# A change to a kernel

A Trainium2 kernel in Tile for eight cores. Each change is traced through the code before it is run; then its result is given, and at the end why.

## The inputs

From the reference program:

~~~python
D_MODEL = 1024
BATCH = 1
SEQ = 1024
DEPTH = 1
PLE_DIM = 256
CONV_HEADS = 8
CONV_HEAD_DIM = 64
CONV_WIDTH = CONV_HEADS * CONV_HEAD_DIM
CONV_K = 3
MLA_HEADS = 8
Q_LORA = 256
KV_LORA = 128
QK_NOPE = 64
QK_ROPE = 32
V_HEAD = 64
MLA_WIDTH = MLA_HEADS * V_HEAD
D_MIX = CONV_WIDTH + MLA_WIDTH
D_IN = 3 * CONV_WIDTH + Q_LORA + KV_LORA + QK_ROPE
D_FF = 2816
FFN_CONV_K = 3
Q_BLOCK = 128
ROPE_THETA = 10000.0
EPS = 1e-6
kernel_name = "hybrid_shortconv_mla_convffn_ple"
_first_inputs = setup_float32
_narrow_inputs = setup_float32
~~~

The reference program's inputs, by name, type and shape, before any split over the cores:

~~~text
x: bfloat16 [1, 1024, 1024]
p: bfloat16 [1, 1, 1024, 256]
norm_mix_g: bfloat16 [1, 1024]
w_in: bfloat16 [1, 1024, 1952]
conv_w: bfloat16 [1, 3, 512]
q_norm_g: bfloat16 [1, 256]
w_uq: bfloat16 [1, 256, 768]
kv_norm_g: bfloat16 [1, 128]
w_ukv: bfloat16 [1, 128, 1024]
w_o: bfloat16 [1, 1024, 1024]
norm_ffn_g: bfloat16 [1, 1024]
w_up: bfloat16 [1, 1024, 5632]
ffn_conv_w: bfloat16 [1, 3, 5632]
ffn_conv_b: bfloat16 [1, 5632]
w_down: bfloat16 [1, 2816, 1024]
ple_norm_g: bfloat16 [1, 1024]
w_ple_gate: bfloat16 [1, 1024, 1024]
w_ple_proj: bfloat16 [1, 256, 1024]
final_norm_g: bfloat16 [1024]
~~~

## The kernel

This version passes the check below. Parts that the changes do not touch are left out, as marked.

~~~python
import ml_dtypes
import numpy as np
import concourse.bass as bass
import concourse.tile as tile
from concourse import mybir
from concourse.libnrt import CoreAddress, get_dma_mask_from_physical, logical_to_physical_core_id
BF = mybir.dt.bfloat16
F32 = mybir.dt.float32
ALU = mybir.AluOpType
ACTF = mybir.ActivationFunctionType
AX = mybir.AxisListType
G8 = [list(range(8))]
D = 1024
T = 128
NH = 8
EPS = 1e-6
DFF = 2816
PW = DFF // 4
FW = 384
def input_shard_spec():
    sh = ("core_a", "core_b", "hbm")
    return {"p": (None, None, sh, None)}
def kernel(tc, ins, outs):
# ... lines 24 to 26 left out
    E = mybir.EngineType
# ... lines 28 to 32 left out
    cos, sin = np.cos(ang), np.sin(ang)
    tbl = np.concatenate([cos, cos, -sin, sin], axis=1).astype(np.float32)
    tbl_d = nc.inline_tensor(tbl, name="ropetbl")
    hm = np.ones((8, 128, 2), dtype=np.float32)
    hm[0, :, 0] = 0.0
    hm[7, :, 1] = 0.0
# ... lines 39 to 47 left out
    with ExitStack() as es:
# ... lines 49 to 51 left out
        def after(i, j):
            tc.add_manual_dep(i.ins, j.ins.name, mybir.DependencyInfo(mybir.DependencyClass.Sync, mybir.DependencyReason.DATA),
                              reason="keep the DMA engines free for the exchange")
        nc.scalar.preload_act_table_set("natural_log_exp_and_others")
        wlat = wts.tile([128, 8, 416], BF, name="wlat")
        nc.scalar.dma_start(out=wlat[:, 0:2, :], in_=w_in[:, 0:2, 1536:1952])
        X = act.tile([128, D], BF, name="X")
        nc.sync.dma_start(out=X[:], in_=x[0, bass.ds(pid * T, T), :])
        ident = cst.tile([128, 128], BF, name="ident")
# ... lines 61 to 63 left out
        rows = cst.tile([8, 128], BF, name="rows")
        nc.scalar.dma_start(out=rows[0:8, :], in_=ins["norm_mix_g"][0].rearrange("(a b) -> a b", b=128))
        tb = cst.tile([128, 64], F32, name="tb")
        nc.sync.dma_start(out=tb[:], in_=tbl_d[bass.ds(pid * T, T), :])
        rows1 = cst.tile([16, 128], BF, name="rows1")
# ... lines 69 to 71 left out
        wukv = wts.tile([128, 1024], BF, name="wukv")
        nc.sync.dma_start(out=wukv[:], in_=ins["w_ukv"][0])
        wuq = wts.tile([128, 2, 768], BF, name="wuq")
        nc.sync.dma_start(out=wuq[:], in_=ins["w_uq"][0].rearrange("(kt k) n -> k kt n", k=128))
        hmk = cst.tile([128, 2], F32, name="hmk")
        late = []
        def big(nm):
            return wts.tile([128, 2048], BF, tag="big", bufs=16, name=nm)
        rows2 = cst.tile([16, 128], BF, name="rows2")
        frow = cst.tile([4, 2 * FW], BF, name="frow")
        emk = cst.tile([128, 2], F32, name="emk")
        P_t = act.tile([128, 256], BF, name="P_t")
# ... lines 84 to 92 left out
        def small():
            if smalls:
                o, i_ = smalls.pop(0)
                late.append(nc.sync.dma_start(out=o, in_=i_))
        wcv = []
        for jh in range(2):
            vs = [None] * 3
            for i in (0, 2, 1):
# ... lines 101 to 103 left out
                if jh == 0 and i == 0:
                    XH = act.tile([2, D], BF, name="XH", tag="fct", bufs=4)
                    nc.sync.dma_start(out=XH[0:1, :], in_=x[0, bass.ds((pid * T + 1023) % 1024, 1), :])
                    nc.sync.dma_start(out=XH[1:2, :], in_=x[0, bass.ds((pid * T + 128) % 1024, 1), :])
                    nc.sync.dma_start(out=hmk[:], in_=hm_d[bass.ds(pid, 1), :, :].rearrange("o a b -> (o a) b"))
                if jh == 0 and i == 2:
                    wcv02 = dm
# ... lines 111 to 125 left out
        wup = wts.tile([128, 8, 2 * FW], BF, name="wup")
# ... lines 127 to 129 left out
        wpp = wts.tile([128, 2, D], BF, name="wpp")
# ... lines 131 to 134 left out
        def w_gate(a, b):
            for i in range(a, b):
                v = big(f"wg{i}")[:].rearrange("k (kt n) -> k kt n", kt=2)
                (late, late, late5, late5)[i].append(nc.sync.dma_start(out=v, in_=w_gt[:, i * 2:(i + 1) * 2, :]))
                wg.extend([v[:, 0, :], v[:, 1, :]])
        w_gate(0, 2)
        gfin = wts.tile([128, D], BF, name="gfin")
        late.append(nc.sync.dma_start(out=gfin[:], in_=ins["final_norm_g"].rearrange("(o n) -> o n", o=1).broadcast_to([128, D])))
        wd = []
        w_down = ins["w_down"][0].rearrange("(p q) n -> q p n", q=PW)
# ... lines 145 to 167 left out
        mhalf = cst.tile([128, 2], F32, name="mhalf")
        nc.gpsimd.memset(mhalf[:], -0.5)
        def rstd_of(ms, n=128, nm="", add=None):
            r = act.tile([n, 1], F32, name="rstd" + nm)
            if add is not None:
                me = act.tile([n, 1], F32, name="mse" + nm)
                nc.gpsimd.tensor_scalar(out=me[:], in0=ms, scalar1=add, scalar2=None, op0=ALU.add)
                ms = me[:]
            nc.gpsimd.tensor_tensor(out=r[:], in0=ms, in1=mhalf[0:n, 0:1], op=ALU.pow)
            return r
        def rstd_act(ms, add, nm):
            r = act.tile([128, 1], F32, name="rstd" + nm)
            if add is None:
                nc.scalar.activation(r[:], ms, ACTF.Ln)
            else:
                nc.scalar.activation(r[:], ms, ACTF.Ln, bias=add)
            nc.scalar.activation(r[:], r[:], ACTF.Exp, scale=-0.5)
            return r
        junk = act.tile([128, D], BF, name="junk")
        KH = [(0, 2), (2, 4), (4, 8)]
        kTh = [act.tile([98, 8, b - a, T], BF, name=f"kT{a}") for a, b in KH]
        kOf = [(i, h - a) for i, (a, b) in enumerate(KH) for h in range(a, b)]
        vA = act.tile([128, 8, 520], BF, name="vA")
        qT = act.tile([98, 8, T], BF, name="qT")
        yT = act.tile([128, 8, T], BF, name="yT")
        x2 = act.tile([128, D], F32, name="x2")
        wtmp = cst.tile([128, 1], F32, name="wtmp")
        pj = act.tile([128, D], F32, name="pj")
        ALL = {E.PE, E.DVE, E.Activation}
        SC = 96.0 ** -0.5
        zz = act.tile([128, 512], BF, name="zz", tag="pt", bufs=4)
        nc.gpsimd.memset(zz[:], 0.0)
        ones = act.tile([128, 128], F32, name="ones")
        nc.gpsimd.memset(ones[:], 1.0)
        kO = act.tile([98, 8, T], BF, name="kO", tag="kO")
        nc.gpsimd.memset(kO[96:98, :, :], 1.0)
        vO = act.tile([128, 8, 65], BF, name="vO")
        nc.gpsimd.memset(vO[:, :, 64:65], 1.0)
        kvs = ExitStack()
        cc = kvs.enter_context(tc.collective(replica_groups=G8, shared_outs=[k[:] for k in kTh] + [vA[:]], sems=4))
        wu8 = wukv[:].rearrange("l (h c) -> l h c", h=8)
        wq8 = wuq[:].rearrange("l k (h c) -> l k h c", h=8)
        with tc.psum_pool(name="ps1", bufs=1) as ps, tc.manual_schedule(engines=ALL | {E.Pool}):
            def tpose(dst, src, n=128):
                nc.tensor.transpose(dst, src, ident[0:n, 0:n])
            gv = cst.tile([128, 40], F32, name="gv")
            fcw = cst.tile([128, 6, 4], F32, name="fcw")
            vp = ps.tile([128, 40], BF, name="vp", tag="tp", bufs=2)
            lp = ps.tile([128, 512], F32, name="mm", bufs=5)
            k4 = ps.tile([96, 4, 128], F32, name="k4")
            def spin(n, w=390):
                for _ in range(n):
                    nc.tensor.matmul(k4[:].rearrange("a b c -> a (b c)")[:, 0:w], zz[:, 0:96], zz[:, 0:w], start=True, stop=True)
            spin(6)
            tpose(vp[:, 0:8], rows[0:8, :], 8)
            hT = act.tile([128, 8, 128], BF, name="hT", tag="H")
            hTn = act.tile([128, 8, 130], BF, name="hTn")
            hpA = ps.tile([128, 5, 128], BF, name="tp", bufs=2)
            hpB = ps.tile([128, 3, 128], BF, name="tp", bufs=2)
            ms = act.tile([128, 2], F32, name="ms")
            nc.vector.tensor_tensor_reduce(out=junk[:, 0:512], in0=X[:, 0:512], in1=X[:, 0:512], scale=1.0 / D, scalar=EPS,
                                           op0=ALU.mult, op1=ALU.add, accum_out=ms[:, 0:1])
            nc.scalar.activation(junk[:, 512:1024], X[:, 512:1024], ACTF.Square, scale=float(D) ** -0.5, accum_out=ms[:, 1:2])
            nc.scalar.copy(gv[:, 0:8], vp[:, 0:8])
            msx = act.tile([128, 1], F32, name="msx")
            nc.gpsimd.tensor_tensor(out=msx[:], in0=ms[:, 0:1], in1=ms[:, 1:2], op=ALU.add)
            rs = rstd_of(msx[:], nm="x")
            emx = act.tile([128, 1], F32, name="emx")
            nc.gpsimd.tensor_scalar(out=emx[:], in0=msx[:], scalar1=EPS, scalar2=None, op0=ALU.mult)
            for kt in range(8):
                tpose((hpA[:, kt, :] if kt < 5 else hpB[:, kt - 5, :]), X[:, kt * 128:(kt + 1) * 128])
            for a, b in ((0, 3), (3, 5)):
                nc.vector.tensor_tensor(out=hT[:, a:b, :], in0=hpA[:, a:b, :],
                                        in1=gv[:, a:b].unsqueeze(2).broadcast_to([128, b - a, 128]), op=ALU.mult)
            for kt in range(5, 8):
                nc.scalar.activation(hT[:, kt, :], hpB[:, kt - 5, :], ACTF.Copy, scale=gv[:, kt:kt + 1])
            def rstd_lat(m, nm):
                return rstd_act(m, emx[:], nm)
            spin(2)
            for kt in range(8):
                nc.tensor.matmul(lp[:, 256:416], hT[:, kt, :], wlat[:, kt, 256:416], start=kt == 0, stop=kt == 7)
            dgx = act.tile([128, 128], F32, name="dgx")
            nc.scalar.activation(dgx[:], ident[:], ACTF.Copy, scale=rs[:])
            lq = ps.tile([128, 512], F32, name="mm", bufs=5)
            for kt in range(8):
                nc.tensor.matmul(lq[:, 0:256], hT[:, kt, :], wlat[:, kt, 0:256], start=kt == 0, stop=kt == 7)
            rbp = ps.tile([128, 128], F32, name="mm", bufs=5)
            nc.tensor.matmul(rbp[:], ones[:], dgx[:], start=True, stop=True)
            rb = act.tile([128, 128], F32, name="rb")
            mk = act.tile([128, 1], F32, name="mk")
            nc.scalar.activation(junk[:, 0:128], lp[:, 256:384], ACTF.Square, scale=128.0 ** -0.5, accum_out=mk[:])
            rk = rstd_lat(mk[:], "k")
            mq = act.tile([128, 1], F32, name="mq")
            nc.scalar.activation(junk[:, 128:384], lq[:, 0:256], ACTF.Square, scale=1.0 / 16, accum_out=mq[:])
            rq = rstd_lat(mq[:], "q")
            vp = ps.tile([128, 40], BF, name="vp", tag="tp", bufs=2)
            tpose(vp[:, 0:15], rows1[0:15, :], 15)
            tbr = cst.tile([128, 64], F32, name="tbr")
            nc.vector.tensor_scalar(out=tbr[:], in0=tb[:], scalar1=rs[:], scalar2=None, op0=ALU.mult)
            def rope(dst, src, h, nm, tb=tb, mid=lambda: None):
                t1 = act.tile([128, h, 32], F32, name="rt1" + nm, tag="fct" if h > 1 else "rt1", bufs=4 if h > 1 else 1)
                t2 = act.tile([128, h, 32], F32, name="rt2" + nm, tag="fct" if h > 1 else "rt2", bufs=4 if h > 1 else 1)
                nc.vector.tensor_tensor(out=t1[:], in0=src, in1=tb[:, 0:32].unsqueeze(1).broadcast_to([128, h, 32]), op=ALU.mult)
                nc.vector.tensor_tensor(out=t2[:, :, 0:16], in0=src[:, :, 16:32],
                                        in1=tb[:, 32:48].unsqueeze(1).broadcast_to([128, h, 16]), op=ALU.mult)
                nc.vector.tensor_tensor(out=t2[:, :, 16:32], in0=src[:, :, 0:16],
                                        in1=tb[:, 48:64].unsqueeze(1).broadcast_to([128, h, 16]), op=ALU.mult)
                mid()
                nc.vector.tensor_tensor(out=dst, in0=t1[:], in1=t2[:], op=ALU.add)
            krt = act.tile([128, 1, 32], BF, name="krt")
            cN = act.tile([128, 128], BF, name="cN")
            cp = ps.tile([128, 128], BF, name="tp", bufs=2)
            def norm_c():
                nc.vector.tensor_scalar(out=cN[:], in0=lp[:, 256:384], scalar1=rk[:], scalar2=None, op0=ALU.mult)
                nc.vector.tensor_copy(gv[:, 8:23], vp[:, 0:15])
                tpose(cp[:], cN[:])
            rope(krt[:], lp[:, 384:416].rearrange("a (h b) -> a h b", h=1), 1, "k", tbr, norm_c)
            kps = []
            for h0, h1 in ((0, 2), (2, 4)):
                kp = ps.tile([96, h1 - h0, 128], F32, name="mm", bufs=5)
                nc.tensor.matmul(kp[64:96], krt[:, 0, :], ident[:].unsqueeze(1).broadcast_to([128, h1 - h0, 128]), start=True, stop=True)
                kps.append(kp)
            def hTn_(eng, a, b):
                eng.tensor_tensor(out=hTn[:, a:b, 1:129], in0=hT[:, a:b, :],
                                  in1=rb[:].unsqueeze(1).broadcast_to([128, b - a, 128]), op=ALU.mult)
            hsq = act.tile([128, 8, 2], F32, name="hsq")
            hht = act.tile([128, 8, 2], F32, name="hht")
            spin(1)
            qN = act.tile([128, 256], BF, name="qN")
            nc.vector.tensor_scalar(out=qN[:], in0=lq[:, 0:256], scalar1=rq[:], scalar2=None, op0=ALU.mult)
            def conv_mm(j, i, dst):
                for kt in range(8):
                    nc.tensor.matmul(dst, wcv[j // 2][i][:, kt, (j % 2) * 128:(j % 2 + 1) * 128], hTn[:, kt, :], start=kt == 0, stop=kt == 7)
            xss = {}
            def conv_sb(j, ct, a=0, b=3):
                if a == 0:
                    xss[j] = act.tile([128, 3, 130], F32, name="xs", bufs=2)
                nc.scalar.copy(xss[j][:, a:b, :], ct)
            def conv_ops(j):
                xs = xss[j]
                u = act.tile([128, 130], F32, name="u", bufs=2)
                t = act.tile([128, 128], F32, name="cvt", bufs=2)
                t2 = [act.tile([128, 128], F32, name="cvt2", bufs=2) for _ in range(2)]
                def tap(k, dst):
                    return lambda: nc.gpsimd.tensor_scalar(out=dst[:], in0=u[:, k:k + 128], scalar1=gv[:, 11 + 4 * k + j:12 + 4 * k + j],
                                                           scalar2=None, op0=ALU.mult)
                def add(k):
                    return lambda: nc.gpsimd.tensor_tensor(out=t[:], in0=t[:], in1=t2[k][:], op=ALU.add)
                return [lambda: nc.gpsimd.tensor_tensor(out=u[:], in0=xs[:, 0, :], in1=xs[:, 1, :], op=ALU.mult),
                        tap(0, t), tap(1, t2[0]), tap(2, t2[1]), add(0), add(1),
                        lambda: nc.gpsimd.tensor_tensor(out=yT[:, j, :], in0=xs[:, 2, 1:129], in1=t[:], op=ALU.mult)]
            def conv_dve(j):
                xs = xss[j]
                u = act.tile([128, 130], F32, name="u", bufs=2)
                nc.vector.tensor_tensor(out=u[:], in0=xs[:, 0, :], in1=xs[:, 1, :], op=ALU.mult)
                t = act.tile([128, 128], F32, name="cvt", bufs=2)
                nc.vector.tensor_scalar(out=t[:], in0=u[:, 0:128], scalar1=gv[:, 11 + j:12 + j], scalar2=None, op0=ALU.mult)
                for k in (1, 2):
                    nc.vector.scalar_tensor_tensor(out=t[:], in0=u[:, k:k + 128], scalar=gv[:, 11 + 4 * k + j:12 + 4 * k + j], in1=t[:],
                                                   op0=ALU.mult, op1=ALU.add)
                nc.vector.tensor_tensor(out=yT[:, j, :], in0=xs[:, 2, 1:129], in1=t[:], op=ALU.mult)
            def ksend(i):
                a, b = KH[i]
                return cc.remote_dma_broadcast_einops(
                    kTh[i][:].rearrange("d r h t -> d r (h t)"), kO[:, a:b, :].rearrange("d h t -> d (h t)"),
                    remote_sem=cc.sems[i], repeat="R p f -> S p R f")
            cT = act.tile([128, 128], BF, name="cT")
            nc.scalar.activation(cT[:], cp[:], ACTF.Copy, scale=gv[:, 8:9])
            nc.scalar.copy(rb[:], rbp[:])
            hTn_(nc.gpsimd, 5, 8)
            for i, h0 in enumerate((0, 2)):
                for h in (h0, h0 + 1):
                    nc.tensor.matmul(kps[i][0:64, h - h0, :], wu8[:, h, 0:64], cT[:], start=True, stop=True)
            qp = ps.tile([128, 2, 128], BF, name="tp", bufs=2)
            qnT = act.tile([128, 2, 128], BF, name="qnT")
            for k in range(2):
                tpose(qp[:, k, :], qN[:, k * 128:(k + 1) * 128])
            nc.tensor.matmul(k4[64:96], krt[:, 0, :], ident[:].unsqueeze(1).broadcast_to([128, 4, 128]), start=True, stop=True)
            for h in range(4, 8):
                nc.tensor.matmul(k4[0:64, h - 4, :], wu8[:, h, 0:64], cT[:], start=True, stop=True)
            nc.vector.tensor_tensor(out=qnT[:], in0=qp[:], in1=gv[:, 9:11].unsqueeze(2).broadcast_to([128, 2, 128]), op=ALU.mult)
            nc.scalar.copy(kO[0:96, 0:2, :], kps[0][:])
            inc = [ksend(0)]
            after(wcv02, nc.scalar.copy(kO[0:96, 2:4, :], kps[1][:]))
            inc.append(ksend(1))
            nc.scalar.copy(kO[0:96, 4:8, :], k4[:])
            hhp = ps.tile([128, 8, 2], BF, name="hhp", tag="tp", bufs=2)
            for kt in range(8):
                tpose(hhp[:, kt, :], XH[:, kt * 128:(kt + 1) * 128], 2)
            nc.vector.tensor_copy(hht[:], hhp[:])
            nc.vector.tensor_tensor(out=hsq[:], in0=hht[:], in1=hht[:], op=ALU.mult)
            nc.vector.tensor_tensor(out=hht[:], in0=hht[:], in1=gv[:, 0:8].unsqueeze(2).broadcast_to([128, 8, 2]), op=ALU.mult)
            ssp = ps.tile([128, 8, 2], F32, name="ssp", tag="tp", bufs=2)
            nc.tensor.matmul(ssp[:], ones[:], hsq[:], start=True, stop=True)
            msh = act.tile([128, 2], F32, name="msh")
            nc.vector.tensor_reduce(out=msh[:], in_=ssp[:].rearrange("p k h -> p h k"), axis=AX.X, op=ALU.add)
            rh = act.tile([128, 2], F32, name="rh")
            nc.gpsimd.tensor_scalar(out=rh[:], in0=msh[:], scalar1=1.0 / D, scalar2=EPS, op0=ALU.mult, op1=ALU.add)
            nc.gpsimd.tensor_tensor(out=rh[:], in0=rh[:], in1=mhalf[:], op=ALU.pow)
            nc.gpsimd.tensor_tensor(out=rh[:], in0=rh[:], in1=hmk[:], op=ALU.mult)
            inc.append(ksend(2))
            trig = cc.last_trigger
            rp = ps.tile([128, 8, 32], F32, name="mm", bufs=5)
            for k in range(2):
                nc.tensor.matmul(rp[:], qnT[:, k, :], wq8[:, k, :, 64:96], start=k == 0, stop=k == 1)
            qps = [ps.tile([96, 2, 128], F32, name="mm", bufs=5)]
            def qp_(i):
                for h in (2 * i, 2 * i + 1):
                    for k in range(2):
                        nc.tensor.matmul(qps[i][0:64, h % 2, :], wq8[:, k, h, 0:64], qnT[:, k, :], start=k == 0, stop=k == 1)
            def qr_(i):
                for h in (2 * i, 2 * i + 1):
                    nc.tensor.matmul(qps[i][64:96, h % 2, :], qrt[:, h, :], ident[:], start=True, stop=True)
            qrt = act.tile([128, 8, 32], BF, name="qrt")
            rope(qrt[:, 0:2], rp[:, 0:2], 2, "q0")
            qp_(0)
            vp2 = ps.tile([128, 512], F32, name="mm", bufs=5)
            nc.tensor.matmul(vp2[:], cT[:], wu8[:, :, 64:128], start=True, stop=True)
            nc.scalar.copy(vO[:, :, 0:64], vp2[:].rearrange("t (h c) -> t h c", h=8))
            hTn_(nc.gpsimd, 0, 5)
            nc.gpsimd.tensor_tensor(out=hTn[:, :, 0:130:129], in0=hht[:], in1=rh[:].unsqueeze(1).broadcast_to([128, 8, 2]), op=ALU.mult)
            incv = cc.remote_dma_broadcast_einops(vA[:], vO[:].rearrange("t h c -> t (h c)"),
                                                  remote_sem=cc.sems[3], repeat="R p f -> S p R f")
            qps += [ps.tile([96, 2, 128], F32, name="mm", bufs=5) for _ in range(3)]
            rope(qrt[:, 2:8], rp[:, 2:8], 6, "q")
            qp_(1)
            qr_(0)
            nc.scalar.copy(qT[0:96, 0:2, :], qps[0][:])
            qp_(2)
            qp_(3)
            for i in range(1, 4):
                qr_(i)
            nc.vector.tensor_copy(qT[0:96, 2:4, :], qps[1][:])
            for i in range(2, 4):
                nc.scalar.copy(qT[0:96, 2 * i:2 * i + 2, :], qps[i][:])
            with kvs:
                for dm in late:
                    after(dm, trig)
                for i, n, dst in ((0, inc[0], kTh[0][:]), (1, inc[1], kTh[1][:]), (2, inc[2], kTh[2][:]), (3, incv, vA[:])):
                    cc.wait_inc(cc.sems[i], n, acquire=[dst])
        yM = act.tile([128, 8, 64], BF, name="yM")
        x1 = act.tile([128, D], F32, name="x1")
        x1b = act.tile([128, D], BF, name="H")
        m1 = act.tile([128, 4], F32, name="m1")
        pT = act.tile([128, 2, 128], BF, name="pT")
        hfO = act.tile([128, 8, T], BF, name="hfO", tag="kO")
        hfT = act.tile([128, 64 * T], BF, name="hfT")
        HC = [(0, 1), (1, 2), (2, 4), (4, 6), (6, 8)]
        hfA = [hfT[:, a * 8 * T:b * 8 * T].rearrange("p (r k t) -> p r k t", r=8, k=b - a) for a, b in HC]
        hfk = [hfA[i][:, :, kt - a, :] for i, (a, b) in enumerate(HC) for kt in range(a, b)]
        hfs = ExitStack()
        with tc.psum_pool(name="ps2", bufs=1, reuse_waits="tile") as ps, tc.manual_schedule(engines=ALL | {E.Pool}):
            nms, s1t, m3s, pts, os_ = {}, {}, {}, {}, {}
            def S(i):
                h, n = i // 2, i % 2
                s1 = s1t[i] = ps.tile([128, 512], F32, name="s1", bufs=3)
                nc.tensor.matmul(s1[:], qT[0:96, h, :], kTh[kOf[h][0]][0:96, n * 4:(n + 1) * 4, kOf[h][1], :], start=True, stop=True)
            def R(i):
                b, c = i // 4, i % 4
                if c == 0:
                    nms[b] = act.tile([128, 2, 2], F32, name="nm", bufs=2)
                nc.vector.tensor_reduce(out=nms[b][:, c // 2, c % 2:c % 2 + 1], in_=s1t[i][:], axis=AX.X, op=ALU.max, negate=True)
            def M(b):
                m3 = m3s[b] = act.tile([128, 2, 2], BF, name="m3", bufs=2)
                mm = act.tile([128, 2], F32, name="mmn", bufs=2)
                for e in range(2):
                    nc.gpsimd.tensor_scalar(out=mm[:, e:e + 1], in0=nms[b][:, e, 0:1], scalar1=nms[b][:, e, 1:2], scalar2=None, op0=ALU.min)
                nc.gpsimd.tensor_copy(m3[:, :, 0], mm[:])
                nc.gpsimd.tensor_tensor(out=m3[:, :, 1], in0=mm[:], in1=m3[:, :, 0], op=ALU.subtract)
            def mp_(b):
                mp = ps.tile([2, 2, 128], BF, name="mp", bufs=1)
                for i in range(2):
                    nc.tensor.transpose(mp[:, i, :], m3s[b][:, i, :], ident[:])
                nc.scalar.copy(qT[96:98, b * 2:b * 2 + 2, :], mp[:])
            def s2_(h, n):
                s2 = ps.tile([128, 4, 128], F32, name="s2", bufs=2)
                for r in range(4):
                    nc.tensor.matmul(s2[:, r, :], kTh[kOf[h][0]][:, n * 4 + r, kOf[h][1], :], qT[:, h, :], start=True, stop=True)
                pt = pts[h, n] = act.tile([128, 4, 128], BF, name="pt", bufs=4)
                nc.scalar.activation(pt[:], s2[:], ACTF.Exp, scale=SC)
            def o_(h, n):
                b, i = h // 2, h % 2
                if i == 0 and n == 0:
                    os_[b] = ps.tile([128, 2, 65], F32, name="o", bufs=1)
                for r in range(4):
                    nc.tensor.matmul(os_[b][:, i, :], pts[h, n][:, r, :], vA[:, n * 4 + r, h * 65:(h + 1) * 65],
                                     start=n == 0 and r == 0, stop=n == 1 and r == 3)
            def N(b):
                o = os_[b]
                rz = act.tile([128, 2], F32, name="rz", bufs=2)
                nc.vector.reciprocal(rz[:], o[:, :, 64])
                nc.vector.tensor_tensor(out=yM[:, b * 2:b * 2 + 2, :], in0=o[:, :, 0:64],
                                        in1=rz[:].unsqueeze(2).broadcast_to([128, 2, 64]), op=ALU.mult)
            def y_(b):
                yp = ps.tile([128, 128], BF, name="yp", tag="mp", bufs=1)
                nc.tensor.transpose(yp[:], yM[:, 2 * b:2 * b + 2, :].rearrange("a b c -> a (b c)"), ident[:])
                nc.scalar.copy(yT[:, 4 + b, :], yp[:])
            def rows_T():
                vp = ps.tile([128, 40 + 256], BF, name="vp", tag="mp", bufs=1)
                nc.tensor.transpose(vp[:, 0:16], rows2[:], ident[0:16, 0:16])
                srcs = [frow[:, 128 + 256 * gu + 128 * i:256 + 256 * gu + 128 * i] for i in range(2) for gu in range(2)]
                srcs += [frow[:, bass.ds(par * 640, 128)], frow[:, bass.ds(640 - par * 640, 128)]]
                for i, src in enumerate(srcs):
                    nc.tensor.transpose(vp[:, 16 + i * 4:20 + i * 4], src, ident[0:4, 0:4])
                for k in range(2):
                    nc.tensor.transpose(vp[:, 40 + k * 128:168 + k * 128], P_t[:, k * 128:(k + 1) * 128], ident[:])
                nc.scalar.copy(gv[:, 24:40], vp[:, 0:16])
                nc.scalar.copy(fcw[:].rearrange("p i k -> p (i k)"), vp[:, 16:40])
                nc.scalar.copy(pT[:].rearrange("p k t -> p (k t)"), vp[:, 40:296])
            op = []
            hx = slice(0, 512), slice(512, 768), slice(768, 1024)
            def x_():
                for n in range(3):
                    op.append(ps.tile([128, 512], F32, name="s1", bufs=3)[:, 0:hx[n].stop - hx[n].start])
                    nc.tensor.matmul(op[n], ident[:], X[:, hx[n]], start=True, stop=False)
            def w_(kt, last=False, ns=(0, 1, 2)):
                for n in ns:
                    nc.tensor.matmul(op[n], yT[:, kt, :], wo[kt][:, hx[n]], start=False, stop=last)
            cvt = {}
            def cv_(j, c, t=None, k=None):
                t = j if t is None else t
                k = c if k is None else k
                if k == 0:
                    cvt[t] = ps.tile([128, 3, 130], F32, name="cv", bufs=1)
                conv_mm(j, (0, 2, 1)[c], cvt[t][:, k, :])
            pq = []
            hfc = []
            def pump(n):
                for f in pq[:n]:
                    f()
                del pq[:n]
            def SR(i):
                S(i)
                if i % 4 == 3 and i > 8:
                    N(i // 4 - 2)
                R(i)
                if i % 4 == 3:
                    M(i // 4)
                    if i == 7:
                        hfc.append(hfs.enter_context(tc.collective(replica_groups=G8, shared_outs=[hfT[:]], sems=5)))
                    pump(4)
            for i in range(7):
                SR(i)
                if i in (2, 3):
                    cv_(i - 2, 0, "a", i - 2)
                if i in (5, 6):
                    cv_(i - 5, 1, "c", i - 5)
                if i == 3:
                    for j in range(2):
                        conv_sb(j, cvt["a"][:, j:j + 1, :], 0, 1)
            for j in range(2):
                conv_sb(j, cvt["c"][:, j:j + 1, :], 1, 2)
            for b in range(2):
                h = 2 * b
                mp_(b)
                if b > 0:
                    cv_(0, 2, "b", 0)
                    o_(h - 1, 0)
                    o_(h - 1, 1)
                SR(4 * b + 7)
                s2_(h, 0)
                SR(4 * b + 8)
                s2_(h, 1)
                SR(4 * b + 9)
                s2_(h + 1, 0)
                o_(h, 0)
                if b > 0:
                    y_(b - 1)
                SR(4 * b + 10)
                s2_(h + 1, 1)
                o_(h, 1)
            cv_(1, 2, "b", 1)
            mp_(2)
            for j in range(2):
                conv_sb(j, cvt["b"][:, j:j + 1, :], 2, 3)
# ... lines 543 to 588 left out
            ms1 = act.tile([128, 1], F32, name="msf")
            def sq1(n):
                nc.scalar.activation(junk[:, hx[n]], op[n], ACTF.Square, scale=float(D) ** -0.5, accum_out=m1[:, n:n + 1])
# ... lines 592 to 594 left out
            sqj = act.tile([128, 256], F32, name="gt", tag="fct", bufs=4)
            nc.vector.tensor_tensor_reduce(out=sqj[:], in0=x1b[:, hx[1]], in1=x1b[:, hx[1]], scale=1.0 / D, scalar=EPS,
                                           op0=ALU.mult, op1=ALU.add, accum_out=m1[:, 1:2])
            nc.vector.tensor_scalar(out=ms1[:], in0=m1[:, 0:1], scalar1=m1[:, 1:2], scalar2=m1[:, 2:3], op0=ALU.add, op1=ALU.add)
            nc.scalar.copy(x1b[:, hx[0]], op[0])
            r1 = rstd_act(ms1[:], None, "f")
            nc.vector.tensor_copy(x1b[:, hx[2]], op[2])
            dg = act.tile([128, 128], BF, name="dg")
            nc.vector.tensor_scalar(out=dg[:], in0=ident[:], scalar1=r1[:], scalar2=None, op0=ALU.mult)
            nc.vector.tensor_copy(x1[:, hx[2]], op[2])
            for n in range(2):
                nc.scalar.copy(x1[:, hx[n]], op[n])
        with tc.psum_pool(name="ps3", bufs=1, reuse_waits="tile") as ps, tc.manual_schedule(engines={E.PE, E.DVE, E.Activation}):
            cc = hfc[0]
            incs = []
            wsp = wup[:, 0, :]
            def send(c):
                incs.append(cc.remote_dma_broadcast_einops(
                    hfA[c].rearrange("p r a t -> p r (a t)"), hfO[:, HC[c][0]:HC[c][1], :].rearrange("p a t -> p (a t)"),
                    remote_sem=cc.sems[c], repeat="R p f -> S p R f"))
                if c == 3:
                    for dm in late2:
                        after(dm, cc.last_trigger)
            ps.tile([128, 2, 512], F32, name="pad")
            hps = [ps.tile([128, 2, 128], F32, name=f"tp{c}") for c in range(4)]
            spt = hps[3][:].rearrange("p a b -> p (a b)")
            pjp = [ps.tile([128, 512], F32, name=f"pj{n}") for n in range(2)]
# ... lines 622 to 624 left out
            for _ in range(5):
                nc.tensor.matmul(spt, wsp[:, 128:256], wsp[:, 128:384], start=True, stop=True)
            for c, (a, b) in enumerate(HC):
                hp = hps[(c + 1) % 4] if c < 4 else ps.tile([128, 2, 128], F32, name="tp1")
                for kt in range(a, b):
                    nc.tensor.matmul(hp[:, kt - a, :], x1b[:, kt * 128:(kt + 1) * 128], dg[:], start=True, stop=True)
                if c in (1, 3):
                    for kt in range(a, b):
                        nc.scalar.activation(hfO[:, kt, :], hp[:, kt - a, :], ACTF.Copy, scale=gv[:, 24 + kt:25 + kt])
                else:
                    nc.vector.tensor_tensor(out=hfO[:, a:b, :], in0=hp[:, 0:b - a, :],
                                            in1=gv[:, 24 + a:24 + b].unsqueeze(2).broadcast_to([128, b - a, 128]), op=ALU.mult)
                send(c)
            for n in range(2):
                nc.scalar.copy(pj[:, n * 512:(n + 1) * 512], pjp[n][:])
            nc.scalar.activation(wtmp[:], hfO[:, 7, 0:1], ACTF.Silu)
        ups = ExitStack()
        ps = ups.enter_context(tc.psum_pool(name="ps4", bufs=1, reuse_waits="tile"))
        def up_tile(i):
            return ps.tile([128, 8, 128], F32, name=f"up{i}")
        def wup_(kt, i, gu):
            return wup[:, kt, 128 + 256 * gu + 128 * i:256 + 256 * gu + 128 * i]
# ... lines 647 to 658 left out
        sT = act.tile([128, 4, 8, T], BF, name="sT", tag="vA")
        sA = [sT[:, 0], sT[:, 1], sT[64:128, 2], sT[64:128, 3]]
        wtap = act.tile([128, 2], F32, name="wtap")
        sB = act.tile([128, D], BF, name="sB")
        nc.gpsimd.memset(sB[64:128, :], 0.0)
        with tc.collective(replica_groups=G8, shared_outs=[sT[:]], sems=4) as cc:
          with ups, tc.manual_schedule(engines=ALL | {E.Pool}):
            incs = []
            def center(a, w, n):
                t = act.tile([128, D], F32, name="fct", bufs=4)[:, 0:n]
                nc.scalar.activation(t, a, ACTF.Identity, bias=w[3], scale=w[1])
                return t
            def outer(t, a, w, n):
                nc.vector.scalar_tensor_tensor(out=t[:, 1:n], in0=a[:, 0:n - 1], scalar=w[0], in1=t[:, 1:n], op0=ALU.mult, op1=ALU.add)
                nc.vector.scalar_tensor_tensor(out=t[:, 0:n - 1], in0=a[:, 1:n], scalar=w[2], in1=t[:, 0:n - 1], op0=ALU.mult, op1=ALU.add)
            def conv(a, w, n):
                t = center(a, w, n)
                outer(t, a, w, n)
                return t
            def taps(i):
                return [fcw[:, i, k:k + 1] for k in range(4)]
            def send(i, src, op, dms):
                incs.append(cc.remote_dma_broadcast_einops(sA[i], src.rearrange("c (r t) -> c r t", r=8),
                                                           remote_sem=cc.sems[i], rearrange="R P S F -> S P R F"))
                for dm in dms:
                    after(dm, op)
            nc.vector.tensor_tensor(out=wtap[:], in0=fcw[:, 5, 0:3:2], in1=emk[:], op=ALU.mult)
            runs = [((1 - pid // 4) * 4, 4), ((pid // 4) * 4 + (1 - (pid // 2) % 2) * 2, 2), (pid // 2 * 2 + 1 - par, 1)]
            def up(i, seq):
                for kt, gu in seq:
                    for o, n in runs:
                        nc.tensor.matmul(abs_[i][gu][:, bass.ds(o, n), :], wup_(kt, i, gu), hfk[kt][:, bass.ds(o, n), :],
                                         start=kt == 0 and n == 4, stop=kt == 7 and n != 2)
                return [a[:].rearrange("c r t -> c (r t)") for a in abs_[i]]
            def glu(i, ts, dms):
                nc.scalar.activation(ts[0], ts[0], ACTF.Silu)
                sO = act.tile([128, D], BF, name="sO", bufs=2)
                send(i, sO[:], (nc.gpsimd, nc.vector)[i].tensor_tensor(out=sO[:], in0=ts[0], in1=ts[1], op=ALU.mult), dms)
            ab0 = up(0, [(kt, gu) for gu, a, b in ((1, 0, 4), (0, 0, 2), (1, 4, 6), (0, 2, 6), (1, 6, 8), (0, 6, 8)) for kt in range(a, b)])
            t0 = [None, conv(ab0[1], taps(1), D)]
# ... lines 699 to 720 left out
            eg = act.tile([128, 2], F32, name="eg")
            nc.vector.tensor_tensor(out=eg[:], in0=af[:, 512:514], in1=wtap[:], op=ALU.mult)
            nc.vector.tensor_tensor(out=t[:, 0:512:511], in0=t[:, 0:512:511], in1=eg[:], op=ALU.add)
            sgA = act.tile([128, D], F32, name="fct", bufs=4)[64:128]
            nc.scalar.activation(sgA, tA[0:64], ACTF.Silu)
            sO = act.tile([128, D], BF, name="sO", bufs=2)
            op = nc.vector.tensor_tensor(out=sO[64:128, :], in0=sgA, in1=tA[64:128], op=ALU.mult)
            send(2, sO[64:128, :], op, [])
            sg = act.tile([128, D], F32, name="fct", bufs=4)[64:128, 0:512]
# ... lines 730 to 732 left out
          for i in range(4):
            cc.wait_inc(cc.sems[i], incs[i], acquire=[sA[i]])
        nc.scalar.copy(sT[0:64, 2, 0:4, :], sT[64:128, 2, 4:8, :])
        nc.scalar.activation(wtmp[64:128], sT[64:128, 2, 0, 0:1], ACTF.Sigmoid)
        bS = act.tile([128, 2, T], BF, name="bS")
        for h in range(2):
            nc.vector.tensor_tensor(out=bS[64 - 64 * h:128 - 64 * h], in0=sT[64:128, 3, 4 * h:4 * h + 4:2, :],
                                    in1=sT[64:128, 3, 4 * h + 1:4 * h + 4:2, :], op=ALU.add)
        x2b = act.tile([128, D], BF, name="H")
        ppT = act.tile([128, 8, T], BF, name="ppT")
        with tc.psum_pool(name="ps5", bufs=1, reuse_waits="tile") as ps, \
# ... lines 744 to 746 left out
            gps = [ps.tile([128, 512], F32, name=f"gp{q}")[:, 0:cols[q].stop - cols[q].start] for q in range(2)]
            dn = [ps.tile([128, 512], F32, name=f"dn{n}")[:, 0:dcol[n].stop - dcol[n].start] for n in range(2)]
            hp = [ps.tile([128, 2, 256], F32, name="tp", bufs=2)]
            hp.append(ps.tile([128, 2, 256], F32, name="tp", bufs=2))
            dn.append(ps.tile([128, 512], F32, name="dn2")[:, 0:dcol[2].stop - dcol[2].start])
            gps.append(ps.tile([128, 512], F32, name="gp2")[:, 0:256])
            m2 = act.tile([128, 4], F32, name="m2")
            def dn_(i, n):
                for r in range(len(wd[i])):
                    nc.tensor.matmul(dn[n], bS[:, r, :] if i == 3 else sT[:, i, r, :], wd[i][r][:, dcol[n]],
                                     start=(i == 0 and r == 0), stop=(i == 3 and r == 1))
            def x2_(n):
                nc.vector.tensor_tensor(out=x2b[:, dcol[n]], in0=dn[n], in1=x1[:, dcol[n]], op=ALU.add)
            def sq2(n):
                nc.scalar.activation(junk[:, dcol[n]], x2b[:, dcol[n]], ACTF.Square, scale=float(D) ** -0.5, accum_out=m2[:, n:n + 1])
            def x2f(n):
                nc.vector.tensor_tensor(out=x2[:, dcol[n]], in0=dn[n], in1=x1[:, dcol[n]], op=ALU.add)
            def t2_(c):
                if c >= 2:
                    hp.append(ps.tile([128, 2, 256], F32, name="tp", bufs=2))
                for i in range(2):
                    nc.tensor.matmul(hp[c][:, i, 0:128], x2b[:, (2 * c + i) * 128:(2 * c + i + 1) * 128], ident[:], start=True, stop=True)
            def ev(c):
                if c % 2 == 0:
                    for i in range(2):
                        kt = 2 * c + i
                        nc.scalar.activation(ppT[:, kt, :], hp[c][:, i, 0:128], ACTF.Copy, scale=gv[:, 32 + kt:33 + kt])
                else:
                    nc.vector.tensor_tensor(out=ppT[:, 2 * c:2 * c + 2, :], in0=hp[c][:, :, 0:128],
                                            in1=gv[:, 32 + 2 * c:34 + 2 * c].unsqueeze(2).broadcast_to([128, 2, 128]), op=ALU.mult)
            def gate(q, k0, k1):
                for kt in range(k0, k1):
                    nc.tensor.matmul(gps[q], ppT[:, kt, :], wg[kt][:, cols[q]], start=kt == 0, stop=kt == 7)
# ... lines 780 to 800 left out
            gate(1, 0, 4)
            nc.vector.tensor_scalar(out=m2[:, 3:4], in0=m2[:, 0:1], scalar1=m2[:, 2:3], scalar2=EPS, op0=ALU.add, op1=ALU.add)
            ms2 = act.tile([128, 1], F32, name="msp")
            nc.vector.tensor_tensor(out=ms2[:], in0=m2[:, 3:4], in1=m2[:, 1:2], op=ALU.add)
            r2 = rstd_of(ms2[:], nm="p")
            x2f(0)
# ... lines 807 to 809 left out
            gps.append(ps.tile([128, 512], F32, name="dn0")[:, 0:128])
# ... lines 811 to 813 left out
            m4 = act.tile([128, 4], F32, name="m4")
            m5 = act.tile([128, 2], F32, name="m5")
            gts = {}
            def sg_(q):
                gts[q] = act.tile([128, 512], F32, name="gt", tag="fct", bufs=4)[:, 0:cols[q].stop - cols[q].start]
                nc.scalar.activation(gts[q], gps[q], ACTF.Sigmoid, scale=r2[:])
            def mu_(q):
                nc.vector.tensor_tensor(out=gts[q], in0=gts[q], in1=pj[:, cols[q]], op=ALU.mult)
            def ad_(q):
                nc.vector.tensor_tensor(out=x3[:, cols[q]], in0=gts[q], in1=x2[:, cols[q]], op=ALU.add)
            def sq(q, sl):
                nc.scalar.activation(junk[:, sl], x3[:, sl], ACTF.Square, scale=float(D) ** -0.5, accum_out=m4[:, q:q + 1])
            def fin(q):
                nc.gpsimd.tensor_tensor(out=xg[:, cols[q]], in0=x3[:, cols[q]], in1=gfin[:, cols[q]], op=ALU.mult)
            for q in range(4):
                sg_(q)
                mu_(q)
                if q == 0:
                    nc.gpsimd.tensor_tensor(out=x3[:, cols[0]], in0=gts[0], in1=x2[:, cols[0]], op=ALU.add)
                    fin(0)
                elif q == 1:
# ... lines 835 to 839 left out
            sq(1, slice(640, 896))
            nc.vector.tensor_tensor_reduce(out=gts[3], in0=x3[:, 896:D], in1=x3[:, 896:D], scale=1.0 / D, scalar=EPS,
                                           op0=ALU.mult, op1=ALU.add, accum_out=m4[:, 2:3])
            nc.vector.tensor_scalar(out=m5[:, 1:2], in0=m4[:, 0:1], scalar1=m4[:, 1:2], scalar2=m4[:, 2:3], op0=ALU.add, op1=ALU.add)
            rz = rstd_of(m5[:, 1:2], nm="z")
            nc.vector.tensor_tensor(out=xg[:, 640:D], in0=x3[:, 640:D], in1=gfin[:, 640:D], op=ALU.mult)
            oO = act.tile([128, D], BF, name="oO")
            nc.vector.tensor_scalar(out=oO[:, 0:640], in0=xg[:, 0:640], scalar1=rz[:], scalar2=None, op0=ALU.mult)
            nc.scalar.activation(oO[:, 640:1024], xg[:, 640:1024], ACTF.Copy, scale=rz[:])
        with ExitStack():
            oA = act.tile([128, 8, D], BF, name="oA", tag="hfT")
            rows_of = out[0].rearrange("(r t) n -> t r n", r=8)
            with tc.collective(replica_groups=G8, shared_outs=[oA[:]], sems=7) as cc:
                def route(arm, src, dst):
                    base = arm.logical - arm.logical % 8
                    a, b = (logical_to_physical_core_id(base + r, arm.node_id_4) for r in (src, dst))
                    return CoreAddress.from_physical(b), get_dma_mask_from_physical(a, b)
# ... lines 857 to 870 left out
~~~

## The check

Each version is built for the chip and then run in the instruction-level simulator with its race detector on. The run must end, and the outputs must be finite and agree with the reference within bounds. A version can fail by a data race, a semaphore race, a deadlock, NaN or inf, wrong values, a read of memory that it has not written, or a refusal by the build. The simulator fills memory that was never written with NaN and refuses most reads of bytes that still belong to an earlier tile. Tile gives a tile its slot at its first write; tiles of one tag take their slots in the order in which the code first writes them, while other ready work may be reordered; a deadlock over slots is found when the kernel is built. The race detector takes semaphore waits and drains, with what follows from them, as order. Queue order serves between TensorE's matmuls and transposes, except in the row-tile case below; on another engine it does not order a compute instruction's write after an earlier compute instruction's read, whatever the distance. It also counts as data races, when nothing orders them, two engines on one PSUM bank and 32-partition quadrant, reads included; two matmuls from different row tiles of one tiling mode into one bank and quadrant; and two Pool instructions in which different Q7 cores both read or both write the same 16 partitions, the cores being counted from each operand's start partition. A wait on an engine's compute instruction covers its earlier compute instructions. Most reads of SBUF or PSUM bytes last written under another tensor's name are refused, padding included.

## Change 1, to the kernel above

~~~diff
--- before.py
+++ after.py
@@ -218,7 +218,7 @@
             def spin(n, w=390):
                 for _ in range(n):
                     nc.tensor.matmul(k4[:].rearrange("a b c -> a (b c)")[:, 0:w], zz[:, 0:96], zz[:, 0:w], start=True, stop=True)
-            spin(6)
+            spin(7)
             tpose(vp[:, 0:8], rows[0:8, :], 8)
             hT = act.tile([128, 8, 128], BF, name="hT", tag="H")
             hTn = act.tile([128, 8, 130], BF, name="hTn")
@@ -227,8 +227,8 @@
             ms = act.tile([128, 2], F32, name="ms")
             nc.vector.tensor_tensor_reduce(out=junk[:, 0:512], in0=X[:, 0:512], in1=X[:, 0:512], scale=1.0 / D, scalar=EPS,
                                            op0=ALU.mult, op1=ALU.add, accum_out=ms[:, 0:1])
+            nc.scalar.copy(gv[:, 0:8], vp[:, 0:8])
             nc.scalar.activation(junk[:, 512:1024], X[:, 512:1024], ACTF.Square, scale=float(D) ** -0.5, accum_out=ms[:, 1:2])
-            nc.scalar.copy(gv[:, 0:8], vp[:, 0:8])
             msx = act.tile([128, 1], F32, name="msx")
             nc.gpsimd.tensor_tensor(out=msx[:], in0=ms[:, 0:1], in1=ms[:, 1:2], op=ALU.add)
             rs = rstd_of(msx[:], nm="x")
@@ -291,6 +291,8 @@
                 eng.tensor_tensor(out=hTn[:, a:b, 1:129], in0=hT[:, a:b, :],
                                   in1=rb[:].unsqueeze(1).broadcast_to([128, b - a, 128]), op=ALU.mult)
             hsq = act.tile([128, 8, 2], F32, name="hsq")
+            msh = act.tile([128, 2], F32, name="msh")
+            ssp = ps.tile([128, 8, 2], F32, name="ssp", tag="tp", bufs=2)
             hht = act.tile([128, 8, 2], F32, name="hht")
             spin(1)
             qN = act.tile([128, 256], BF, name="qN")
@@ -351,20 +353,7 @@
             after(wcv02, nc.scalar.copy(kO[0:96, 2:4, :], kps[1][:]))
             inc.append(ksend(1))
             nc.scalar.copy(kO[0:96, 4:8, :], k4[:])
-            hhp = ps.tile([128, 8, 2], BF, name="hhp", tag="tp", bufs=2)
-            for kt in range(8):
-                tpose(hhp[:, kt, :], XH[:, kt * 128:(kt + 1) * 128], 2)
-            nc.vector.tensor_copy(hht[:], hhp[:])
-            nc.vector.tensor_tensor(out=hsq[:], in0=hht[:], in1=hht[:], op=ALU.mult)
-            nc.vector.tensor_tensor(out=hht[:], in0=hht[:], in1=gv[:, 0:8].unsqueeze(2).broadcast_to([128, 8, 2]), op=ALU.mult)
-            ssp = ps.tile([128, 8, 2], F32, name="ssp", tag="tp", bufs=2)
-            nc.tensor.matmul(ssp[:], ones[:], hsq[:], start=True, stop=True)
-            msh = act.tile([128, 2], F32, name="msh")
-            nc.vector.tensor_reduce(out=msh[:], in_=ssp[:].rearrange("p k h -> p h k"), axis=AX.X, op=ALU.add)
-            rh = act.tile([128, 2], F32, name="rh")
-            nc.gpsimd.tensor_scalar(out=rh[:], in0=msh[:], scalar1=1.0 / D, scalar2=EPS, op0=ALU.mult, op1=ALU.add)
-            nc.gpsimd.tensor_tensor(out=rh[:], in0=rh[:], in1=mhalf[:], op=ALU.pow)
-            nc.gpsimd.tensor_tensor(out=rh[:], in0=rh[:], in1=hmk[:], op=ALU.mult)
+            hTn_(nc.gpsimd, 0, 5)
             inc.append(ksend(2))
             trig = cc.last_trigger
             rp = ps.tile([128, 8, 32], F32, name="mm", bufs=5)
@@ -384,17 +373,28 @@
             vp2 = ps.tile([128, 512], F32, name="mm", bufs=5)
             nc.tensor.matmul(vp2[:], cT[:], wu8[:, :, 64:128], start=True, stop=True)
             nc.scalar.copy(vO[:, :, 0:64], vp2[:].rearrange("t (h c) -> t h c", h=8))
-            hTn_(nc.gpsimd, 0, 5)
-            nc.gpsimd.tensor_tensor(out=hTn[:, :, 0:130:129], in0=hht[:], in1=rh[:].unsqueeze(1).broadcast_to([128, 8, 2]), op=ALU.mult)
             incv = cc.remote_dma_broadcast_einops(vA[:], vO[:].rearrange("t h c -> t (h c)"),
                                                   remote_sem=cc.sems[3], repeat="R p f -> S p R f")
             qps += [ps.tile([96, 2, 128], F32, name="mm", bufs=5) for _ in range(3)]
-            rope(qrt[:, 2:8], rp[:, 2:8], 6, "q")
+            hhp = ps.tile([128, 8, 2], BF, name="hhp", tag="tp", bufs=2)
+            for kt in range(8):
+                tpose(hhp[:, kt, :], XH[:, kt * 128:(kt + 1) * 128], 2)
+            nc.vector.tensor_copy(hht[:], hhp[:])
+            nc.vector.tensor_tensor(out=hsq[:], in0=hht[:], in1=hht[:], op=ALU.mult)
+            nc.tensor.matmul(ssp[:], ones[:], hsq[:], start=True, stop=True)
+            nc.vector.tensor_tensor(out=hht[:], in0=hht[:], in1=gv[:, 0:8].unsqueeze(2).broadcast_to([128, 8, 2]), op=ALU.mult)
+            rope(qrt[:, 2:8], rp[:, 2:8], 6, "q", mid=lambda: nc.vector.tensor_reduce(
+                out=msh[:], in_=ssp[:].rearrange("p k h -> p h k"), axis=AX.X, op=ALU.add))
             qp_(1)
             qr_(0)
             nc.scalar.copy(qT[0:96, 0:2, :], qps[0][:])
             qp_(2)
             qp_(3)
+            rh = act.tile([128, 2], F32, name="rh")
+            nc.gpsimd.tensor_scalar(out=rh[:], in0=msh[:], scalar1=1.0 / D, scalar2=EPS, op0=ALU.mult, op1=ALU.add)
+            nc.gpsimd.tensor_tensor(out=rh[:], in0=rh[:], in1=mhalf[:], op=ALU.pow)
+            nc.gpsimd.tensor_tensor(out=rh[:], in0=rh[:], in1=hmk[:], op=ALU.mult)
+            nc.gpsimd.tensor_tensor(out=hTn[:, :, 0:130:129], in0=hht[:], in1=rh[:].unsqueeze(1).broadcast_to([128, 8, 2]), op=ALU.mult)
             for i in range(1, 4):
                 qr_(i)
             nc.vector.tensor_copy(qT[0:96, 2:4, :], qps[1][:])
@@ -512,7 +512,7 @@
                     cv_(i - 2, 0, "a", i - 2)
                 if i in (5, 6):
                     cv_(i - 5, 1, "c", i - 5)
-                if i == 3:
+                if i == 4:
                     for j in range(2):
                         conv_sb(j, cvt["a"][:, j:j + 1, :], 0, 1)
             for j in range(2):
~~~

### Trace

1. Hunks in order.
 - `spin(6)` becomes `spin(7)`: one more matmul into `k4` from `zz`.
 - `nc.scalar.copy(gv[:, 0:8], vp[:, 0:8])` moves ahead of the ACT Square on `X[:, 512:1024]`.
 - The `msh` and `ssp` `tile()` calls move up (tag `tp`, 2 slots).
 - The halo block (`hhp`, `hht`, `hsq`, `ssp`, `msh`, `rh`) leaves its place before `ksend(2)`; `hTn_(nc.gpsimd, 0, 5)` takes that place.
 - The halo block returns after `incv`, with the reduce as `mid` of rope "q"; the Pool `rh` chain and the edge write of `hTn` follow `qp_(3)`.
 - The first `conv_sb` pair moves from trip i=3 to i=4.

2. Seventh spin: it writes `k4` columns 0:390 of 512 with `start=True`, reading `zz`, which Pool fills with `memset` first. The real `k4` matmuls come later on TensorE with `start=True`; no value survives.

3. ACT swap: can ACT block on something behind Square? The copy waits for the transpose of `rows`, fed by a DMA, `ident` and the spins; none needs Square. `hpB` is the third `tp` tile and needs `vp`'s slot, which the copy now frees sooner. Square still writes only `junk[:, 512:1024]` and `ms[:, 1:2]`, both before `msx` reads.

4. `tp` slots: does the early `ssp` tile() steal one? Slots go at first write, so the order is vp(0), hpA(1), hpB(0), vp(1), cp(0), qp(1), hhp(0), ssp(1). `hhp` waits for ACT's `cT` read of `cp`; `ssp` waits for DVE's `qnT` read of `qp`. Both readers stand earlier in their queues. The sequence is also the old one.

5. Early `hTn_(0,5)`: it reads `hT` 0:5, written by DVE, and `rb`, written by `nc.scalar.copy(rb[:], rbp[:])` well above. It writes columns 1:129 of `hTn`; rows 5:8 were done by the previous Pool call. All operands are in SBUF and start at partition 0, so each Q7 core keeps its partitions. `ksend(2)` now sits behind it in Pool order, waiting on `kO[0:96, 4:8, :]`, which needs no `hTn`.

6. DVE and TensorE cycle? TensorE: `rp`, `qp_(0)`, `vp2`, eight `hhp` transposes, `ssp`, then `qp_(1)`. DVE: rope q0, copy to `hht`, `hsq`, `hht` times `gv`, rope q's three products, reduce of `ssp`, add. `ssp` needs `hsq`, already ahead on DVE; the reduce needs `ssp`, already ahead on TensorE. `qr_(0)` needs `qrt[:, 0:2]` from q0. `qr_(1)` needs the add of rope q, which waits only on the products and, in queue order, the reduce. No circle.

7. `mm` slots (5): lp, lq, rbp, kp0, kp1, then rp, q0, vp2, q1, q2 on those, and q3 on whichever is first free, at worst `rp`'s. `rp`'s last reads are products before `mid`, so `qp_(3)` waits on DVE work that waits only on earlier TensorE work.

8. The `fct` tag: `XH` now lives longer. Tiles: XH, rt1q0, rt2q0, rt1q, rt2q, five on four slots. rt2q needs XH or a q0 tile released. XH's readers are the transposes, whose result DVE has already copied before rope q starts; the q0 tiles end with the q0 add. Either way it is free or waited for.

9. `XH` and `hmk` DMAs: could they be held by `trig` or `wcv02`? Both are issued at jh=0, i=0, before `wcv02 = dm` at i=2, and neither is appended to `late` in print. Nothing circular.

10. Values: `hsq` reads the raw `hht` before the in-place scaling, as formerly. `msh` is whole before `rh`; the edge write uses scaled `hht` and masked `rh`, columns 0 and 129. `conv_mm` first reads `hTn` in `ps2`, after that Pool write in code; Tile tracks the RAW and the DVE WAR on `hht`.

11. PSUM conflicts: `ssp`'s bank is read by DVE while TensorE writes `mm` banks; separate tiles, separate banks. `rh` reads SBUF `msh`, so Pool never touches PSUM. The `ps2` pool's first writers of that bank must wait for the reduce, which `reuse_waits="tile"` covers.

12. `conv_sb` at i=4: `cvt["a"]` is filled at i=2 (plane 0) and i=3 (plane 1). The single `cv` slot is retaken at i=5 by "c". The copies at i=4 precede that and read only planes 0 and 1. Trip 6 fills "c" plane 1, copied after the loop.

13. Weighing: no fault was found. The riskiest access is the late reduce of `ssp` inside rope q; it closes through `nc.tensor.matmul(ssp[:], ones[:], hsq[:], start=True, stop=True)`, which stands ahead of it with its inputs ready. The forecast is a pass.

Verdict before the run: it passes the check (chance of passing: 90 in 100).

### Result

The version passed the check.

## Why change 1 passed

A near version read memory that it had not written, or went out of bounds:

~~~text
concourse.bass_interp.WorkerFailure: Worker process crashed during simulation: 2 (exit code 1), 5 (exit code 1), 6 (exit code 1)
Worker 2 raised RuntimeError: Attempt to read data for sbuf tensor hTn_256 (id: 66) accessed memory that's partially uninitialized
(The other workers' errors are in this exception's `raised`, and on stderr.)
~~~

From that version to this one:

~~~diff
--- before.py
+++ after.py
@@ -354,4 +354,5 @@
             inc.append(ksend(1))
             nc.scalar.copy(kO[0:96, 4:8, :], k4[:])
+            hTn_(nc.gpsimd, 0, 5)
             inc.append(ksend(2))
             trig = cc.last_trigger
~~~

`hTn` has 8 rows of 130 columns, and `conv_mm` reads all of them through `hTn[:, kt, :]` for kt 0 to 7. Three Pool writes must fill it: `hTn_(nc.gpsimd, 5, 8)` gives rows 5 to 7 at columns 1:129, `hTn_(nc.gpsimd, 0, 5)` gives rows 0 to 4 at the same columns, and the write to `hTn[:, :, 0:130:129]` gives columns 0 and 129 of every row.

The change deletes the second write from its place after the `vO` copy and puts it before `inc.append(ksend(2))`. The near version has the deletion without the insertion, so 5 × 128 = 640 of 1040 elements per partition have no writer. Its message, `hTn_256` "partially uninitialized", matches that gap. It names no instruction; the reader is likely the first `conv_mm` in `ps2`.

The deciding rule is the check's: a matmul's read of SBUF that was never written is refused. The inserted line supplies the writer. Its inputs come earlier in the code: `hT` rows 0 to 4 from the two vector multiplies, and `rb` from `nc.scalar.copy(rb[:], rbp[:])`. Tile orders the later matmuls behind all three writes. The old kernel had the same call further down.

On a chip. No chip run of this version is shown, and a pass in the simulator leaves that open.

The trace in hindsight. The forecast was right. Steps 5 and 10 decided it: step 5 accounts for rows 0:5 and 5:8 at columns 1:129, and step 10 for columns 0 and 129 before `conv_mm`. Together they give the full cover that the near version lacks. Step 13 instead ranked the late `ssp` reduce as riskiest; no run shows that access failing.

Step 5's "in Pool order" for `ksend(2)` and step 11's reliance on `reuse_waits="tile"` are guesses about the library, since no printed line states either. The pass settles the slot doubts of steps 4, 7 and 8 and the queue cycle of step 6.

To carry over. When a change moves one of several partial writes of a tile, list the rows and columns that each remaining write covers and confirm that their union equals what the later read takes, here all 8 rows and 130 columns of `hTn`.
